# A change to a kernel

A Trainium2 kernel in raw Bass. Each change is traced through the code before it is run; then its result is given, and at the end why.

## The inputs

From the reference program:

~~~python
D_MODEL = 1024
BATCH = 1
SEQ = 256
DEPTH = 1
RET_HEADS = 8
RET_HEAD_DIM = 64
RET_WIDTH = RET_HEADS * RET_HEAD_DIM
RET_CHUNK = 128
MLA_HEADS = 8
MLA_NOPE_DIM = 64
MLA_ROPE_DIM = 32
MLA_V_DIM = 64
MLA_Q_RANK = 256
MLA_KV_RANK = 128
MLA_WIDTH = MLA_HEADS * MLA_V_DIM
MIX_WIDTH = RET_WIDTH + MLA_WIDTH
IN_WIDTH = 4 * RET_WIDTH + MLA_Q_RANK + MLA_KV_RANK + MLA_ROPE_DIM
D_FF = 2816
CONV_WIDTH = 3
Q_BLOCK = 128
ROPE_BASE = 10000.0
EPS = 1e-6
ATTN_GROUPS = ((128, 1), (512, 4), (2048, 16))
ATTN_HEADS_PER_GROUP = 8
ATTN_HEAD_DIM = 64
ATTN_BLOCK = 128
N_ATTN_HEADS = len(ATTN_GROUPS) * ATTN_HEADS_PER_GROUP
ATTN_QKV_WIDTH = 3 * N_ATTN_HEADS * ATTN_HEAD_DIM
ATTN_OUT = ATTN_HEADS_PER_GROUP * ATTN_HEAD_DIM
GLA_HEADS = 4
GLA_DK = D_MODEL // 2
GLA_DV = D_MODEL
GLA_HK = GLA_DK // GLA_HEADS
GLA_HV = GLA_DV // GLA_HEADS
GLA_GATE_RANK = 16
GLA_TAU = 16.0
GLA_CHUNK = 64
D_FF_2 = 4 * D_MODEL
N_BRANCHES = 2
D_IN = sum(_IN_SIZES)
def setup_inputs(seed=0):
    out = dict(first_inputs(seed))
    for name, value in second_inputs(seed + 1).items():
        if name != "x":
            out[name + "_2"] = value
    return out
def setup_inputs(seed=0):
    import zlib
    import numpy as np
    out = dict(_drawn_inputs(seed))
    spreads = {}
    factors = {'ret_gn_w': 5.306,
     'mla_q_norm_w': 8.0,
     'mla_kv_norm_w': 8.0,
     'ffn_norm_w': 3.346,
     'conv_b': 6.606,
     'norm1_g_2': 3.893,
     'attn_q_norm_g_2': 8.0,
     'attn_k_norm_g_2': 8.0,
     'gla_gate_bias_2': 4.11,
     'gla_out_norm_g_2': 8.0,
     'branch_gate_bias_2': 4.026,
     'norm2_g_2': 3.252}
    for name, (base, spread) in spreads.items():
        noise = np.random.default_rng([zlib.crc32(name.encode()), seed]).standard_normal(out[name].shape)
        drawn = base * np.exp(spread * noise) if base else spread * noise
        out[name] = __import__('jax').numpy.asarray(drawn.astype(out[name].dtype))
    for name, factor in factors.items():
        out[name] = (out[name] * factor).astype(out[name].dtype)
    return out
~~~

## The kernel

This version passes the check below. Parts that the changes do not touch are left out, as marked.

~~~python
from collections import namedtuple
from contextlib import ExitStack
import numpy as np
import concourse.bass as bass
from concourse import mybir
P = 128
F32 = mybir.dt.float32
F32R = mybir.dt.float32r
I32 = mybir.dt.int32
ALU = mybir.AluOpType
ACT = mybir.ActivationFunctionType
AX = mybir.AxisListType
TOKENS, D = 256, 1024
TT = TOKENS // P
KT = D // P
EPS = 1e-6
RAW, RING = 3, 4
HALF = 1024
RH, RD = 8, 64
RW = RH * RD
# ... lines 21 to 41 left out
for _name, _n in (("attn_norm_w", 8), ("ffn_norm_w", 8), ("norm1_g_2", 8), ("norm2_g_2", 8),
                  ("branch_gate_bias_2", 16), ("ret_gn_w", 4), ("ones", 4), ("mla_q_norm_w", 2), ("mla_kv_norm_w", 1),
# ... lines 44 to 54 left out
C_DIL = C_DECAY + RH * 3 * P
C_LEVEL = C_DIL + 8 * P
C_END = C_LEVEL + (LEVELS + 1) * P
def constants():
# ... lines 59 to 66 left out
    for h in range(RH):
        log_gamma = np.log1p(-(2.0 ** (-5.0 - h)))
        for n, shift in enumerate((0, P, 0)):
            d = shift + i[None, :] - i[:, None]
            at = C_DECAY + (3 * h + n) * P
            t[:, at:at + P] = np.where(d >= 0, np.exp(log_gamma * np.maximum(d, 0)), 0) * RD ** -0.5
# ... lines 73 to 102 left out
def slab_table(w):
    def rows(x, k0, k1, c0, c1):
        return x[k0 * P:k1 * P, c0:c1].rearrange("(k p) c -> p k c", p=P)
    def chunk(x, c0, c1):
        return [(rows(x, k, k + 4, c0, c1), 2 * (c1 - c0), 0) for k in (0, 4)]
# ... lines 108 to 138 left out
SEMAPHORES = (
    "x_in first_x0 first_x1 first_x2 first_x3 first_w0 first_w1 first_w2 act_warm pe_warm ident_in pos_in consts_in vecs_in fw_in gate_up_in levels_in dil_in out_stored "
    "hi_done lo_done mm_done acc_free0 acc_free1 "
# ... lines 142 to 147 left out
    "ret_centred ret_sq ret_y mixed_turned mixed_hi mixed_lo "
# ... lines 149 to 158 left out
def two_blocks_kernel(nc, w, consts, out):
    with ExitStack() as ctx:
        def sb(name, shape, dt=F32):
            return ctx.enter_context(nc.sbuf_tensor(name, shape, dt))
        bank = ctx.enter_context(nc.psum_tensor("bank", [P, 8, 512], F32))
# ... lines 164 to 184 left out
        a_hi, a_lo = a_both[:, 0], a_both[:, 1]
# ... lines 186 to 199 left out
        def column(name, k=0):
            r = VEC[name][0] + k
            return vec[:, r:r + 1]
# ... lines 203 to 214 left out
        decay = area(9408, RH, 3 * P)
        q_pe = area(12480, TT, MH, PE_D)
        ret_w = area(12992, RH, 3 * P)
        ret_out = area(12992, TT, RW)
# ... lines 219 to 225 left out
        rqT = area(21696, RH // 2, TOKENS)
        rkT = area(22720, RH // 2, TOKENS)
# ... lines 228 to 230 left out
        rope_tmp = area(0, 2, RH * RD // 2)
# ... lines 232 to 283 left out
        def turn(dst, src, rows=P):
            return nc.tensor.transpose(dst, src, ident[0:rows, 0:rows])
        block = ctx.enter_context(nc.Block())
        @block.sync
        def _(sp):
            def load_slab(slot, m, dst, src):
                if not isinstance(m, int) or m >= RAW:
                    sp.wait_ge(s.lo_done, m * 2 - 2 * RAW + 2)
                sp.dma_start(dst, src).then_inc(raw_in[slot], 16)
# ... lines 293 to 316 left out
            sp.dma_start(decay, consts[:, C_DECAY:C_DIL].rearrange("p (h c) -> p h c", h=RH)).then_inc(s.consts_in, 16)
            sp.dma_start(gain_row, w.ffn_norm_row.rearrange("(o d) -> o d", o=1).to_broadcast([P, D])).then_inc(s.gain_in, 16)
# ... lines 319 to 338 left out
            sp.dma_start(fw, w.final_norm_w.rearrange("(o d) -> o d", o=1).to_broadcast([P, D])).then_inc(s.fw_in, 16)
# ... lines 340 to 380 left out
        def _(pe):
            def passes(dst, l_hi, l_lo, r_hi, r_lo, start, stop):
                nc.tensor.matmul(dst, l_hi, r_hi, start=start, stop=False)
                nc.tensor.matmul(dst, l_hi, r_lo, start=False, stop=False)
                return nc.tensor.matmul(dst, l_lo, r_hi, start=False, stop=stop)
            LAST = "last"
            def half_rows(n, width, k0, kn, lhs, accs, first, last, ready=None, i=None):
                q = n % RING
                pe.wait_ge(s.lo_done, n + 1 if i is None else i * 12 + n + 1)
                for k in range(kn):
                    if ready:
                        ready(k0 + k)
                    for a in range(TT):
                        for acc, c0, c1 in accs[a]:
                            at = k * width
                            ins = passes(acc, lhs[0][:, k0 + k, a * P:(a + 1) * P], lhs[1][:, k0 + k, a * P:(a + 1) * P],
                                         w_hi[:, q, at + c0:at + c1], w_lo[:, q, at + c0:at + c1],
                                         first and k == 0, last and k == kn - 1)
                ins.then_inc(s.mm_done, 1)
            def last_halves(n, width, ks, kn, lhs, accs, ready=None):
                pe.wait_ge(s.lo_done, n + 2)
                for a in range(TT):
                    for e in range(2):
                        q = (n + e) % RING
                        for k in range(kn):
# ... lines 406 to 408 left out
                            for acc, c0, c1 in accs[a]:
                                at = k * width
                                ins = passes(acc, l_hi, l_lo, w_hi[:, q, at + c0:at + c1], w_lo[:, q, at + c0:at + c1],
# ... lines 412 to 423 left out
            def half_columns(n, kn, c, dst, lhs, i=None, ready=None):
                q = n % RING
                pe.wait_ge(s.lo_done, n + 1 if i is None else i * 12 + n + 1)
                for t in range(c):
                    for k in range(kn):
# ... lines 429 to 432 left out
                        ins = passes(dst[:, t * TOKENS:(t + 1) * TOKENS], wh, wl, lhs[0][:, k, :], lhs[1][:, k, :],
                                     k == 0, k == kn - 1)
                ins.then_inc(s.mm_done, 1)
            def wide_columns(n, acc, i=None, ready=None, src=h_both, ks=range(KT)):
                q = n % RING
                pe.wait_ge(s.lo_done, n + 1 if i is None else i * 12 + n + 1)
                for k in ks:
                    if ready:
                        ready(k)
                    nc.tensor.matmul(acc.rearrange("p (o t) -> p o t", o=2), w_hi[:, q, k * P:(k + 1) * P], src[:, :, k, :],
                                     start=k == 0, stop=False)
                    ins = nc.tensor.matmul(acc[:, 0:TOKENS], w_lo[:, q, k * P:(k + 1) * P], src[:, 0, k, :],
# ... lines 445 to 447 left out
            def turn_x(src, added, banks=(4, 5, 6, 7)):
                for a in range(TT):
                    added(a)
                    for k in range(KT):
                        ins = turn(bank[:, banks[k // 2], k % 2 * TOKENS + a * P:k % 2 * TOKENS + (a + 1) * P],
# ... lines 453 to 455 left out
            def turn_tiles(count, src, done, banks=(4, 5, 6, 7), free=None):
                for k in range(count):
                    b = banks[k // 2]
                    if k % 2 == 0 and free:
                        free(k // 2)
                    for a in range(TT):
                        at = k % 2 * TOKENS + a * P
                        ins = turn(bank[:, b, at:at + P], src(a, k))
                    if k % 2 == 1 or k == count - 1:
                        ins.then_inc(done, 1)
            h, al = (h_hi, h_lo), (a_hi, a_lo)
# ... lines 467 to 477 left out
            turn_tiles(3, lambda a, k: proj[:, a, 2048 + k * P:2176 + k * P], s.latents_turned)
# ... lines 479 to 481 left out
            for a in range(TT):
                for k in range(2):
                    q = (10 + k) % RING
                    ins = passes(bank[:, 6, a * 256:(a + 1) * 256], a_hi[:, k, a * P:(a + 1) * P],
                                 a_lo[:, k, a * P:(a + 1) * P], w_hi[:, q, 512:768], w_lo[:, q, 512:768], k == 0, k == 1)
            ins.then_inc(s.uq_pe_done, 1)
            pe.wait_ge(s.acc_free1, 1)
            for j in range(MH // 2):
                for k in range(2):
                    q = (10 + k) % RING
                    ins = passes(bank[:, 2 + j // 2, j % 2 * TOKENS:(j % 2 + 1) * TOKENS], w_hi[:, q, j * P:(j + 1) * P],
                                 w_lo[:, q, j * P:(j + 1) * P], a_hi[:, k, :], a_lo[:, k, :], k == 0, k == 1)
            ins.then_inc(s.mm_done, 2)
            pe.wait_ge(s.lo_done, 13)
            for j in range(MH // 2):
                q = 12 % RING
                ins = passes(bank[:, 4 + j // 2, j % 2 * TOKENS:(j % 2 + 1) * TOKENS], w_hi[:, q, j * P:(j + 1) * P],
                             w_lo[:, q, j * P:(j + 1) * P], a_hi[:, 2, :], a_lo[:, 2, :], True, True)
# ... lines 500 to 505 left out
            for g in range(2):
                for a in range(TT):
                    turn(bank[:, 2, g * TOKENS + a * P:g * TOKENS + (a + 1) * P],
                         q_pe[:, a, 4 * g:4 * g + 4, :].rearrange("p h c -> p (h c)"))
            for o in range(2):
                for a in range(TT):
                    ins = turn(bank[:, 3, o * TOKENS + a * P:o * TOKENS + (a + 1) * P],
# ... lines 513 to 524 left out
            def fill_units(count):
                for _ in range(count):
# ... lines 527 to 551 left out
            def mla_turn(hd):
# ... lines 553 to 557 left out
                for n in range(3):
                    ins = turn(bank[:, 6, n * P:(n + 1) * P], sT[:, hd // 2 % 2, hd % 2, n * P:(n + 1) * P])
                ins.then_inc(s.mla_turned, 1)
            def mla_value(j):
# ... lines 562 to 570 left out
                for a in range(TT):
                    for e in range(2):
                        at = 32 + 4 * j + 2 * e + a
                        ins = nc.tensor.matmul(bank[e * MV:(e + 1) * MV, 7, TOKENS + a * P:TOKENS + (a + 1) * P],
                                               st[:, at:at + 1].to_broadcast([P, MV]), ident[:], start=True, stop=True)
                ins.then_inc(s.mla_pv, 1)
            def ret_score(j):
# ... lines 578 to 581 left out
                for part in range(2):
                    for e in range(2):
                        r = e * RD
                        q_, k_ = rqT[r:r + RD, j, :], rkT[r:r + RD, j, :]
# ... lines 586 to 594 left out
            for j in range(MH // 2):
                fill_units(2 if j == 0 else 1)
                mla_turn(2 * j)
                if j == 2:
                    pe.wait_ge(s.acc_free1, 4)
                    pe.wait_ge(s.ret_roped, 1)
                    turn_tiles(4, lambda a, k: proj[:, a, k * P:(k + 1) * P], s.ret_q_turned, (2, 3))
# ... lines 602 to 607 left out
                if j == 2:
                    pe.wait_ge(s.ret_qT, 1)
                    pe.wait_ge(s.ret_roped, 2)
                    turn_tiles(4, lambda a, k: proj[:, a, 512 + k * P:640 + k * P], s.ret_k_turned, (2, 3))
                if j == 3:
                    ret_score(1)
                fill_units(1)
                if j == 3:
                    ret_score(2)
                mla_value(j)
                if j + 1 < MH // 2:
                    fill_units(1)
            ret_score(3)
            pe.wait_ge(s.mla_masked, MH)
            for hd in range(RH):
                pe.wait_ge(s.ret_masked, hd + 1)
                v = [proj[:, a, 1024 + hd * RD:1024 + (hd + 1) * RD] for a in range(TT)]
                o = [bank[:, 4 + hd // 4, a * 256 + hd % 4 * RD:a * 256 + (hd % 4 + 1) * RD] for a in range(TT)]
                w_ = ret_w[:, hd, :]
                for n, (a, t) in enumerate(((0, 0), (1, 0), (1, 1))):
                    for e in range(2):
                        q0 = e * P // 2
                        ins = nc.tensor.matmul(o[a][q0:q0 + P // 2], w_[:, n * P + q0:n * P + q0 + P // 2], v[t],
                                               start=t == 0, stop=t == a)
                ins.then_inc(s.ret_o_head, 1)
            pe.wait_ge(s.acc_free0, 5)
            for i in range(8):
                if i < 4:
# ... lines 636 to 647 stand in the diff
                    ins = turn(bank[:, 4 + 2 * a + half, k % 4 * P:(k % 4 + 1) * P], xn[:, a, k * P:(k + 1) * P])
                ins.then_inc(s.x_turned, 1)
            pe.wait_ge(s.lo_done, 32)
            for a in range(TT):
                for k in range(4):
                    q, at = (30 + k // 2) % RING, k % 2 * 512
                    if a == 1 and k == LOW_AT:
                        turn_half(0, 0)
                        turn_half(1, 0)
                    ins = passes(out_bank(C_OUT + 1, a), a_hi[:, k, a * P:(a + 1) * P], a_lo[:, k, a * P:(a + 1) * P],
                                 w_hi[:, q, at:at + 512], w_lo[:, q, at:at + 512], False, k == 3)
                ins.then_inc((s.tile_done, s.mm_done)[a], a + 1)
            turn_half(0, 1)
            def up_part(n, acc, ks):
                q = n % RING
                pe.wait_ge(s.lo_done, n + 1)
                for k in ks:
                    ins = passes(acc[:, 0:TOKENS], w_hi[:, q, k * P:(k + 1) * P], w_lo[:, q, k * P:(k + 1) * P],
                                 h_hi[:, k, :], h_lo[:, k, :], k == 0, k == KT - 1)
                if k == KT - 1:
                    ins.then_inc(s.mm_done, 1)
            def ff1_up(n, e, i=None, j0=None, ready=None):
# ... lines 670 to 674 left out
            down_banks = [[(bank[:, 4 + 2 * a + b, :], 512 * b, 512 * b + 512) for b in range(2)] for a in range(TT)]
            def ff_down(n, at, first, last, act, i=None, lhs=al):
                act()
                for k in range(2):
                    half_rows(n + k, 1024, at + k, 1, lhs, down_banks, first and k == 0, last and k == 1, None, i)
# ... lines 680 to 692 left out
            for a in range(TT):
                ins = nc.tensor.matmul(bank[:, 3, a * P:(a + 1) * P], st[:, 2 + a:3 + a].to_broadcast([P, P]), ident[:],
                                       start=True, stop=True)
            ins.then_inc(s.ffn_row, 1)
            up_part(n1 + 2, bank[:, 2, :], high)
            pe.wait_ge(s.ffn_row_in, 1)
            up_part(n1 + 3, bank[:, 3, :], range(KT))
            for f in range(4):
                if f % 2 == 0:
                    pe.wait_ge(s.ffn_summed, f // 2 + 1)
                up_part(n1 + 4 + f, bank[:, f, :], range(KT))
            pe.wait_ge(s.ffn_scaled, 2)
            ff_down(n1 + 8, 0, True, False, lambda: pe.wait_ge(s.act_lo_done, 1))
            ff1_up(n1 + 10, 0, None, 2, lambda k: pe.wait_ge(s.ffn_lo_done, k // 4 + 1) if k % 4 == 0 else None)
            ff_down(n1 + 14, 2, False, False, lambda: pe.wait_ge(s.act_lo_done, 2))
            with pe.Fori(1, CH1 // 2 - 1) as i:
                ff1_up(n1 + 4, 1, i, 1)
                ff_down(n1 + 8, 0, False, False, lambda: pe.wait_ge(s.act_lo_done, i * 2 + 1), i)
                ff1_up(n1 + 10, 0, i, 2)
                ff_down(n1 + 14, 2, False, False, lambda: pe.wait_ge(s.act_lo_done, i * 2 + 2), i)
            n, last = 2 * M_FF1_LATE, 2 * (CH1 // 2 - 1)
# ... lines 714 to 730 stand in the diff
                pe.wait_ge(s.x_tiles, 2 + a)
                for half in range(2):
                    for k in range(4):
                        ins = turn(bank[:, 4 * a + half, k * P:(k + 1) * P], x[:, a, (4 * half + k) * P:(4 * half + k + 1) * P])
# ... lines 735 to 743 stand in the diff
            pe.wait_ge(s.acc_free1, 5)
# ... lines 745 to 756 stand in the diff
                                     w_hi[:, q, k * 512:(k + 1) * 512], w_lo[:, q, k * 512:(k + 1) * 512], t == 0, t == KT - 1)
                    if a == 1:
                        ins.then_inc(s.mm_done, 1)
            chunk_rows(n2 + 4, C_GLA + 1, 512, h)
            pe.wait_ge(s.acc_free1, 6)
            pe.wait_ge(s.inverse_rms, 2)
            for f in range(2):
                q = (n2 + 8 + f) % RING
                pe.wait_ge(s.lo_done, n2 + 9 + f)
                for k in range(4):
                    ins = passes(bank[0:16, 2, 0:TOKENS], w_hi[:, q, k * 16:(k + 1) * 16], w_lo[:, q, k * 16:(k + 1) * 16],
                                 h_hi[:, 4 * f + k, :], h_lo[:, 4 * f + k, :], f == k == 0, f == 1 and k == 3)
                ins.then_inc(s.mm_done, 1)
            for a in range(TT):
                ins = nc.tensor.matmul(bank[0:16, 3, a * P:(a + 1) * P],
                                       st[:, 8 + a:9 + a].to_broadcast([P, 16]), ident[:], start=True, stop=True)
            ins.then_inc(s.pa_done, 1)
            chunk_rows(n2 + 10, C_GLA + 3, 512, h, halves=(0, 1))
            pe.wait_ge(s.acc_free1, 7)
            pe.wait_ge(s.gate_up_in, 16)
            for hd in range(GH):
# ... lines 778 to 780 left out
            turn_tiles(4, lambda a, k: gqk[:, 0, a, k * P:(k + 1) * P], s.gla_turned, (4, 5))
# ... lines 782 to 784 left out
            turn_tiles(4, lambda a, k: gqk[:, 1, a, k * P:(k + 1) * P], s.gla_turned, (6, 7))
            chunk_rows(n2 + 14, C_GLA + 4, 512, h)
            pe.wait_ge(s.gla_qT, 1)
            for a in range(TT):
                ins = nc.tensor.matmul(bank[:, 4, a * P:(a + 1) * P],
                                       st[:, 8 + a:9 + a].to_broadcast([P, P]), ident[:], start=True, stop=True)
# ... lines 791 to 795 left out
            def turn_heads(t):
# ... lines 797 to 802 left out
                turn_tiles(4, lambda a, k: a_tok[:, t % 3, a, k * P:(k + 1) * P], s.att_turned, (6, 7))
# ... lines 804 to 849 left out
            def fill(parts):
                for _ in range(parts):
# ... lines 852 to 854 left out
                    if part == 0:
# ... lines 856 to 858 left out
                        elif f % 2 == 0 and j >= 2:
                            pe.wait_ge(s.gate_free, j - 1)
                    acc = bank[:, 2 + j % 2, f % 2 * TOKENS:(f % 2 + 1) * TOKENS]
                    for k in (2 * part, 2 * part + 1):
                        wh, wl = w_hi[:, n % RING, k * P:(k + 1) * P], w_lo[:, n % RING, k * P:(k + 1) * P]
                        ins = passes(acc, wh, wl, h_hi[:, k, :], h_lo[:, k, :], k == 0, k == KT - 1)
                    if part == 3:
                        ins.then_inc(s.mm_done, 1)
            def att_score(v):
# ... lines 868 to 871 left out
                elif v >= 2:
# ... lines 873 to 881 left out
            def att_turn(u):
# ... lines 883 to 885 left out
                for b in range(4):
                    ins = turn(bank[:, 6, b * P:(b + 1) * P], p[:, u % 2, b * P:(b + 1) * P])
# ... lines 888 to 903 left out
            for v in range(AH):
# ... lines 905 to 907 left out
                if v + 1 == AH:
                    pe.wait_ge(s.gla_ready, 1)
                    pe.wait_ge(s.att_masked, 2 * AH)
                    turn_tiles(4, lambda a, k: go[:, a, k * P:(k + 1) * P], s.go_turned, (4, 5))
                fill(3)
                if v + 1 == AH:
                    turn_tiles(4, lambda a, k: go[:, a, 512 + k * P:640 + k * P], s.go_turned, (0, 1))
# ... lines 915 to 919 left out
            oa_both, go_both = (a_hi, a_lo), (a_hi[:, 4:12, :], a_lo[:, 4:12, :])
# ... lines 921 to 936 left out
            def turn_last(a):
                pe.wait_ge((s.x_tiles, s.acc_free0)[a], (4, 16)[a])
                for k in range(4):
                    ins = turn(bank[:, 6 + a, k * P:(k + 1) * P], x[:, a, (4 + k) * P:(5 + k) * P])
# ... lines 941 to 943 left out
            turn_tiles(4, lambda a, k: x[:, a, k * P:(k + 1) * P], s.x_turned, (4, 5))
# ... lines 945 to 980 left out
            last_halves(2 * M_END - 2, 1024, (0, 1), 1, h, down_banks)
        @block.scalar
        def _(act):
# ... lines 984 to 988 left out
            def split_hi(n, size, cols, i=None):
# ... lines 990 to 992 left out
                elif half == 0 or n == 3:
                    landed = 16 * (m // RAW + (m % RAW > 0))
                    act.wait_ge(raw_in[m % RAW], landed if i is None else i * 32 + landed)
                if i is not None or n >= RING:
                    act.wait_ge(s.mm_done, n - RING + 1 if i is None else i * 12 + n - RING + 1)
                dst = w_hi[:, n % RING, 0:size]
                if cols:
                    dst = dst.rearrange("p (k c) -> p k c", c=cols // 2)
                nc.scalar.copy(dst, raw_half(m % RAW, half, size, cols)).then_inc(s.hi_done, 1)
            def hi(*ns, i=None):
                for n in ns:
                    _, size, cols = table[n // 2] if n // 2 in table else (None, HALF, ffn_columns(n // 2))
                    split_hi(n, size, cols, i)
            def evacuate(dst, src, c, mm, func=ACT.Copy, rms=None):
                act.wait_ge(s.mm_done, mm)
                if rms is None:
                    ins = nc.scalar.activation(dst, src, func)
                else:
                    for a in range(TT):
                        ins = nc.scalar.activation(dst[:, a], src[:, a], func, scale=st[:, rms + a:rms + a + 1])
                ins.then_inc(acc_free[c % 2], 1)
            def mean_squares():
                for a in range(TT):
# ... lines 1016 to 1028 stand in the diff
            nc.scalar.copy(st[:, 95:96], st[:, 94:95])
            for q in range(4):
                if q > 0:
                    act.wait_ge(first_x[q], 16)
                    for k in (2 * q, 2 * q + 1):
                        ins = nc.scalar.activation(h_hi[:, k, :], xT[:, k, :], ACT.Copy, scale=gain0[:, k:k + 1])
                    ins.then_inc(s.h_hi_done, 1)
                hi(q)
            hi(4, 5)
            act.wait_ge(s.x_in, 16)
            mean_squares()
            hi(6, 7, 8)
            act.wait_ge(s.inverse_rms, 1)
            evacuate(proj[:, :, 2048:2464], pair(0, 416), 0, 4, rms=2)
            act.wait_ge(s.acc_free0, 1)
            for a in range(TT):
                nc.scalar.activation(xn[:, a, 0:QR], proj[:, a, 2048:2304], ACT.Square, scale=QR ** -0.5,
                                     accum_out=st[:, 4 + a:5 + a])
            for a in range(TT):
                ins = nc.scalar.activation(xn[:, a, QR:QR + KVR], proj[:, a, 2304:2432], ACT.Square,
                                           scale=KVR ** -0.5, accum_out=st[:, 6 + a:7 + a])
            ins.then_inc(s.ssq, 1)
# ... lines 1051 to 1053 left out
            turned_hi(a_hi, 0, 3, s.latents_turned, 0,
                      lambda k: column("mla_q_norm_w", k) if k < 2 else column("mla_kv_norm_w"), s.latents_hi)
# ... lines 1056 to 1059 left out
            nc.scalar.activation(st[:, 95:96], column("ones"), ACT.Exp)
# ... lines 1061 to 1091 left out
            def out_hi_mla(j):
                act.wait_ge(s.mla_o, j + 1)
                nc.scalar.copy(a_hi[:, 4 + j, :], o_mla[:, j % 2, :]).then_inc(s.mla_hi, 1)
# ... lines 1095 to 1107 left out
            evacuate(proj[:, :, 1024:1536], pair(7), 7, 20, rms=2)
            inverse_rows(1)
            hi(23)
            out_hi_mla(1)
            mla_weights_back(4)
            act.wait_ge(s.ret_q_turned, 2)
            nc.scalar.copy(flat(rqT), flat(bank[:, 2:4, :])).then_inc(s.ret_qT, 1)
            hi(24)
            mla_weights_back(5)
            weights(3)
            act.wait_ge(s.ret_k_turned, 2)
            nc.scalar.copy(flat(rkT), flat(bank[:, 2:4, :])).then_inc(s.ret_kT, 1)
            inverse_rows(2)
            hi(25)
            out_hi_mla(2)
            mla_weights_back(6)
            hi(26)
            mla_weights_back(7)
            inverse_rows(3)
            evacuate(proj[:, :, 1536:2048], pair(8), 8, 24, ACT.Silu, rms=2)
            out_hi_mla(3)
            hi(27)
# ... lines 1130 to 1136 stand in the diff
                return nc.scalar.activation(squares[:, 2 * a + half, :], x[:, a, cols], ACT.Square, scale=D ** -0.5,
                                            accum_out=st[:, at:at + 1])
            def ffn_hi(a, half):
                act.wait_ge(s.x_turned, 2 * half + a + 1)
                nc.scalar.copy(h_hi[:, 4 * half:4 * half + 4, a * P:(a + 1) * P],
                               bank[:, 4 + 2 * a + half, :].rearrange("p (k t) -> p k t", t=P)).then_inc(s.h_hi_done, 1)
            hi(33)
            act.wait_ge(s.acc_free0, 6)
            half_squares(0, 0)
            half_squares(1, 0)
            ffn_hi(0, 0)
            ffn_hi(1, 0)
            hi(34)
            ffn_hi(0, 1)
            act.wait_ge(s.x_tiles, 1)
            half_squares(0, 1)
            act.wait_ge(s.acc_free1, 5)
            half_squares(1, 1).then_inc(s.ssq, 1)
            ffn_hi(1, 1)
            hi(35, 36)
            act.wait_ge(s.ffn_row, 1)
            nc.scalar.copy(rms_row, bank[:, 3, 0:TOKENS]).then_inc(s.ffn_row_in, 1)
# ... lines 1159 to 1177 left out
            def ff1_chunk(j, e, mm, split1, split2, split3):
# ... lines 1179 to 1191 left out
                nc.scalar.copy(flat(a_hi[:, 2 * e:2 * e + 2, :]), act1[:, e, :]).then_inc(s.act_hi_done, 1)
# ... lines 1193 to 1212 left out
            def act_hi(chunk, e, at):
                act.wait_ge(s.act_ready, chunk + 1)
                nc.scalar.copy(flat(a_hi[:, at:at + 2, :]), act1[:, e, :]).then_inc(s.act_hi_done, 1)
# ... lines 1216 to 1235 left out
            def in2_hi(a, half):
                act.wait_ge(s.x_turned, 4 + 2 * a + half + 1)
                for k in range(4):
                    t = 4 * half + k
                    ins = nc.scalar.activation(h_hi[:, t, a * P:(a + 1) * P], bank[:, 4 * a + half, k * P:(k + 1) * P], ACT.Copy,
                                               scale=column("norm1_g_2", t))
# ... lines 1242 to 1271 left out
            for hd in range(GH):
                ins = nc.scalar.activation(z[:, hd * TOKENS:(hd + 1) * TOKENS],
                                           bank[:, 6 + hd // 2, hd % 2 * TOKENS:(hd % 2 + 1) * TOKENS], ACT.Identity,
                                           bias=column("gla_gate_bias_2", hd))
# ... lines 1276 to 1290 left out
            def heads_out(t):
                nth = t // 3 * 2 + t % 3
                act.wait_ge(s.att_turned, 2 * nth + 2)
                dst = (aqT, akT)[t % 3][:, t // 3 * 4:t // 3 * 4 + 4, :]
                nc.scalar.activation(dst.rearrange("p (b k) t -> p b (k t)", b=2), bank[:, 6:8, :], ACT.Copy,
                                     scale=column(("attn_q_norm_g_2", "attn_k_norm_g_2")[t % 3])).then_inc(s.att_T, 1)
            for t in range(3 * AG + 2):
# ... lines 1298 to 1306 left out
                else:
                    dst = av[:, :, g * 512:g * 512 + 512] if part == 2 else a_tok[:, part]
                    act.wait_ge(s.row_taken, 1)
                    evacuate(dst, pair(C_ATT + t), C_ATT + t, n + 4, rms=12)
# ... lines 1311 to 1333 left out
            def gate(g):
                act.wait_ge(s.gate_free, 2 * g + 2)
                for k in range(4 * g, 4 * g + 4):
                    out_ = gates[k // KT][:, k % KT, :]
                    ins = nc.scalar.activation(out_, out_, ACT.Sigmoid, bias=column("branch_gate_bias_2", k))
# ... lines 1339 to 1344 left out
            def out_hi(a):
                act.wait_ge(s.att_pv, 4 * a + 4)
                nc.scalar.copy(a_hi[:, 0:4, :].rearrange("p k (t o) -> p k t o", o=TT)[:, :, :, a],
# ... lines 1348 to 1364 left out
            turned_hi(a_hi, 4, 4, s.go_turned, 0, lambda k: column("gla_out_norm_g_2", k % 2), s.go_hi)
            turned_hi(a_hi, 8, 4, s.go_turned, 2, lambda k: column("gla_out_norm_g_2", k % 2), s.go_hi, (0, 1))
# ... lines 1367 to 1369 left out
            def mixed_hi(q):
# ... lines 1371 to 1380 left out
            mixed_hi(0)
            hi(n + 10)
            mixed_hi(1)
            hi(n + 11, n + 12, n + 13)
            mixed_hi(2)
            hi(n + 14, n + 15)
            mixed_hi(3)
            hi(*range(n + 16, n + 20))
            hi(n + 20)
            turned_hi(h2_hi, 0, 4, s.x_turned, 8, lambda k: column("norm2_g_2", k), s.h_hi_done)
            hi(n + 21)
            def last_hi(a):
                act.wait_ge(s.x_turned, 11 + a)
                for k in range(4):
                    ins = nc.scalar.activation(h2_hi[:, 4 + k, a * P:(a + 1) * P], bank[:, 6 + a, k * P:(k + 1) * P], ACT.Copy,
                                               scale=column("norm2_g_2", 4 + k))
# ... lines 1397 to 1424 left out
        def _(dve):
# ... lines 1426 to 1430 left out
            def lo(*ns, i=None):
                for n in ns:
                    _, size, cols = table[n // 2] if n // 2 in table else (None, HALF, ffn_columns(n // 2))
                    dve.wait_ge(s.hi_done, n + 1 if i is None else i * 12 + n + 1)
                    dst, h = w_lo[:, n % RING, 0:size], w_hi[:, n % RING, 0:size].bitcast(F32)
                    if cols:
                        dst = dst.rearrange("p (k c) -> p k c", c=cols // 2)
                        h = h.rearrange("p (k c) -> p k c", c=cols // 2)
                    nc.vector.tensor_tensor(dst, raw_half(n // 2 % RAW, n % 2, size, cols), h, ALU.subtract).then_inc(
                        s.lo_done, 1)
            def root_guess(v, src, y, t):
                link(nc.vector.tensor_scalar(v, src, EPS, None, ALU.add))
                link(nc.vector.tensor_scalar(t.bitcast(I32), v.bitcast(I32), 1, None, ALU.arith_shift_right))
                return nc.vector.tensor_scalar(y.bitcast(I32), t.bitcast(I32), -1, ROOT_GUESS, ALU.mult, ALU.add)
            def inverse_root(v, src=None, done=None, count=None):
                n = v.shape[1]
                y, t = newton[:, 0, 0:n], newton[:, 1, 0:n]
                link(root_guess(v, v if src is None else src, y, t))
                for step in range(3):
                    link(nc.vector.scalar_tensor_tensor(t, y, -0.5, v, ALU.mult, ALU.mult))
                    link(nc.vector.tensor_tensor(t, t, y, ALU.mult))
                    ins = nc.vector.scalar_tensor_tensor(y if step < 2 else v, t, 1.5, y, ALU.add, ALU.mult)
                    if step < 2 or done is None:
                        link(ins)
# ... lines 1455 to 1468 stand in the diff
                x1, x2 = t[:, a, :, 0:half], t[:, a, :, half:width]
                cos, sin = [angle[:, f, a, lane:lane + half].rearrange("p (o f) -> p o f", o=1).to_broadcast(
                    [P, heads, half]) for f in range(2)]
                t1, t2 = [rope_tmp[:, f, 0:heads * half].rearrange("p (h f) -> p h f", f=half) for f in range(2)]
                nc.vector.tensor_tensor(t1, x1, sin, ALU.mult)
                nc.vector.tensor_tensor(t2, x2, sin, ALU.mult)
                nc.vector.tensor_tensor(x1, x1, cos, ALU.mult)
                link(nc.vector.tensor_tensor(x2, x2, cos, ALU.mult))
                nc.vector.tensor_tensor(x1, x1, t2, ALU.subtract)
                return nc.vector.tensor_tensor(x2, x2, t1, ALU.add)
            nc.vector.memset(warm, 0.0).then_inc(s.pe_warm, 1)
            nc.vector.memset(st[:, 94:95], 0.0).then_inc(s.act_warm, 1)
            for q in range(4):
                if q == 0:
                    dve.wait_ge(s.first_x0, 16)
                    for k in range(2):
                        ins = nc.vector.tensor_scalar(h_hi[:, k, :], xT[:, k, :], gain0[:, k:k + 1], None, ALU.mult)
                    link(ins)
                else:
                    dve.wait_ge(s.h_hi_done, q)
                for k in (2 * q, 2 * q + 1):
                    ins = nc.vector.scalar_tensor_tensor(h_lo[:, k, :], xT[:, k, :], gain0[:, k:k + 1],
# ... lines 1491 to 1496 left out
            nc.vector.tensor_scalar(column("attn_q_norm_g_2"), column("attn_q_norm_g_2"), -AD ** -0.5, None, ALU.mult)
# ... lines 1498 to 1526 left out
            turned_lo(a_lo, a_hi, 0, 3, s.latents_hi, 0,
                      lambda k: column("mla_q_norm_w", k) if k < 2 else column("mla_kv_norm_w"), s.latents_lo)
# ... lines 1529 to 1534 left out
            nc.vector.tensor_copy(k_slots[:, :, 0::2, :], key_pe.to_broadcast([P, TT, 3, PE_D]))
            lo(12, 13)
            ret_q, ret_k = [proj[:, :, c:c + 512].rearrange("p a (h c) -> p a h c", c=RD) for c in (0, 512)]
# ... lines 1538 to 1542 left out
            link(rotate(ret_q, RH, RD, 0, 0))
            lo(16)
            rotate(ret_q, RH, RD, 0, 1).then_inc(s.ret_roped, 1)
# ... lines 1546 to 1567 left out
            def out_lo_mla(j):
                dve.wait_ge(s.mla_hi, j + 1)
                nc.vector.tensor_tensor(a_lo[:, 4 + j, :], o_mla[:, j % 2, :], a_hi[:, 4 + j, :].bitcast(F32),
# ... lines 1571 to 1582 left out
            link(rotate(ret_k, RH, RD, 0, 0))
# ... lines 1584 to 1590 left out
            rotate(ret_k, RH, RD, 0, 1).then_inc(s.ret_roped, 1)
# ... lines 1592 to 1608 left out
            out_lo_mla(3)
            oh = proj[:, :, 0:512].rearrange("p a (h c) -> p a h c", c=RD)
            mean = st[:, 48:64].rearrange("p (a h o) -> p a h o", a=2, o=1)
            var = st[:, 64:80].rearrange("p (a h o) -> p a h o", a=2, o=1)
            summed = [bank[:, 4 + r, :].rearrange("p (a h c) -> p a h c", a=2, c=RD) for r in range(2)]
            for r in range(2):
                if r == 1:
                    lo(27)
                dve.wait_ge(s.ret_o_head, 4 * r + 4)
                link(nc.vector.tensor_reduce(st[:, 48:64].rearrange("p (a h) -> p a h", a=2)[:, :, 4 * r:4 * r + 4],
                                             summed[r], AX.X, ALU.add))
            link(nc.vector.tensor_scalar(st[:, 48:64], st[:, 48:64], -1.0 / RD, None, ALU.mult))
            for r in range(2):
                ins = nc.vector.tensor_tensor(oh[:, :, 4 * r:4 * r + 4, :], summed[r],
                                              mean[:, :, 4 * r:4 * r + 4].to_broadcast([P, TT, 4, RD]), ALU.add)
            ins.then_inc(s.ret_centred, 1)
            dve.wait_ge(s.ret_centred, 1)
            dve.wait_ge(s.acc_free0, 5)
            nc.vector.tensor_tensor(ret_out, proj[:, :, 0:512], proj[:, :, 1536:2048], ALU.mult)
            dve.wait_ge(s.ret_sq, 1)
            link(nc.vector.tensor_reduce(st[:, 64:80].rearrange("p (a h) -> p a h", a=2),
                                         xn[:, :, 0:512].rearrange("p a (h c) -> p a h c", c=RD), AX.X, ALU.add))
# ... lines 1631 to 1640 stand in the diff
                xc = x[:, :, 512 * (c - first):512 * (c - first) + 512]
                nc.vector.tensor_tensor(xc, pair(c), xc, ALU.add).then_inc(acc_free[c % 2], 1)
            def add_tile(c, first, a, count, done):
                dve.wait_ge((s.tile_done, s.mm_done)[a], count)
                xc = x[:, a, 512 * (c - first):512 * (c - first) + 512]
                nc.vector.tensor_tensor(xc, out_bank(c, a) if first == C_OUT else pair(c)[:, a], xc, ALU.add).then_inc(done, 1)
            def gained(a, half):
                cols = slice(half * 512, half * 512 + 512)
                nc.vector.tensor_tensor(xn[:, a, cols], x[:, a, cols], gain_row[:, cols], ALU.mult).then_inc(s.x_scaled, 1)
            def ffn_lo(a, half):
                dve.wait_ge(s.h_hi_done, 3 + 2 * half + a + 1)
                ks, ts = slice(4 * half, 4 * half + 4), slice(a * P, (a + 1) * P)
                nc.vector.tensor_tensor(h_lo[:, ks, ts], bank[:, 4 + 2 * a + half, :].rearrange("p (k t) -> p k t", t=P),
                                        h_hi[:, ks, ts].bitcast(F32), ALU.subtract).then_inc(s.h_lo_done, 1)
            lo(32)
            dve.wait_ge(s.mm_done, 30)
            nc.vector.tensor_tensor(x[:, :, 0:512], bank[:, 0:2], x[:, :, 0:512], ALU.add).then_inc(s.acc_free0, 1)
            dve.wait_ge(s.gain_in, 16)
            dve.wait_ge(s.acc_free0, 6)
            gained(0, 0)
            gained(1, 0)
            add_tile(C_OUT + 1, C_OUT, 0, 1, s.x_tiles)
# ... lines 1663 to 1678 left out
            def rescale(half):
                nc.vector.tensor_tensor(scaled[:, half].rearrange("p a (k t) -> p a k t", t=P),
                                        bank[:, 4 + half:8:2].rearrange("p a (k t) -> p a k t", t=P),
                                        rows.to_broadcast([P, TT, 4, P]), ALU.mult).then_inc(s.ffn_scaled, 1)
# ... lines 1683 to 1690 left out
            def up_sum(j, e, v):
                if isinstance(j, int) and j < 2:
                    dve.wait_ge(s.mm_done, 2 * M_FF1 + 4 * j + 2 * v + 2)
                    nc.vector.tensor_tensor(up1[:, v, e, :].rearrange("p (f a t) -> p f a t", f=2, a=TT),
                                            bank[:, 2 * v:2 * v + 2, 0:TOKENS].rearrange("p f (a t) -> p f a t", a=TT),
                                            rms_row.rearrange("p (o a t) -> p o a t", o=1, a=TT).to_broadcast([P, 2, TT, P]),
# ... lines 1697 to 1714 left out
            def ff1_chunk(j, e, split1, split2, split3):
# ... lines 1716 to 1725 left out
                nc.vector.tensor_tensor(flat(a_lo[:, 2 * e:2 * e + 2, :]), act1[:, e, :],
                                        flat(a_hi[:, 2 * e:2 * e + 2, :]).bitcast(F32), ALU.subtract).then_inc(
# ... lines 1728 to 1748 left out
            def act_lo(chunk, e, at):
                dve.wait_ge(s.act_hi_done, chunk + 1)
                nc.vector.tensor_tensor(flat(a_lo[:, at:at + 2, :]), act1[:, e, :], flat(a_hi[:, at:at + 2, :]).bitcast(F32),
# ... lines 1752 to 1772 left out
            def add_down(nth, mm, done, inverse_ms=None, tiles=range(TT)):
                for a in tiles:
# ... lines 1775 to 1780 left out
                    ins.then_inc(done, 1)
            def in2_lo(a, half):
                dve.wait_ge(s.h_hi_done, 7 + 2 * a + half + 1)
                for k in range(4):
                    t = 4 * half + k
                    ins = nc.vector.scalar_tensor_tensor(
                        h_lo[:, t, a * P:(a + 1) * P], bank[:, 4 * a + half, k * P:(k + 1) * P], column("norm1_g_2", t),
# ... lines 1788 to 1828 left out
            def level_distance(t):
                b = 2 * P if t == 0 else 2 << (LEVELS - t)
                r, d = [v.rearrange("p (n t) -> p n t", t=b) for v in (run, z)]
                middle = r[:, :, b // 2 - 1:b // 2].to_broadcast([P, GH * TOKENS // b, b // 2])
# ... lines 1833 to 1838 left out
            def over_rms(t):
                dve.wait_ge(s.root_found, 2 * (t // 3) + t % 3 + 1)
                r = st[:, 48:64].rearrange("p (a h o) -> p a h o", a=2, o=1)
                for a in range(TT):
                    v = a_tok[:, t % 3, a, :].rearrange("p (h c) -> p h c", c=AD)
                    ins = nc.vector.tensor_tensor(v, v, r[:, a].to_broadcast([P, AH, AD]), ALU.mult)
                ins.then_inc(s.att_scaled, 1)
            dve.wait_ge(s.levels_in, 16)
            for t in range(3 * AG + 2):
# ... lines 1848 to 1876 left out
                elif 2 <= t <= 9:
                    lv = LEVELS if t == 9 else LEVELS - t + 1
                    mask = levels[:, lv:lv + 1, :].bitcast(I32).to_broadcast([P, 8, P])
# ... lines 1880 to 1887 left out
            def out_lo(a):
                dve.wait_ge(s.oa_hi, a + 1)
                o_hi, o_lo = [v[:, 0:4, :].rearrange("p k (t o) -> p k t o", o=TT)[:, :, :, a] for v in (a_hi, a_lo)]
                nc.vector.tensor_tensor(o_lo, bank[:, 7, :].rearrange("p (k t) -> p k t", k=4), o_hi.bitcast(F32),
                                        ALU.subtract).then_inc(s.oa_lo, 1)
            def gate_scaled(j):
                dve.wait_ge(s.mm_done, 2 * M_GATE + 2 * j + 2)
                nc.vector.tensor_tensor(gates[j // 4][:, j % 4 * 2:j % 4 * 2 + 2, :],
                                        bank[:, 2 + j % 2, :].rearrange("p (k t) -> p k t", k=2),
                                        r_row.rearrange("p (o t) -> p o t", o=1).to_broadcast([P, 2, TOKENS]),
# ... lines 1898 to 1938 left out
            turned_lo(a_lo, a_hi, 4, 4, s.go_hi, 0, lambda k: column("gla_out_norm_g_2", k % 2), s.go_lo)
            turned_lo(a_lo, a_hi, 8, 4, s.go_hi, 2, lambda k: column("gla_out_norm_g_2", k % 2), s.go_lo, (0, 1))
# ... lines 1941 to 1969 left out
            turned_lo(h2_lo, h2_hi, 0, 4, s.h_hi_done, 11, lambda k: column("norm2_g_2", k), s.h_lo_done)
            lo(n + 21)
            add_tile(C_OUT2 + 1, C_OUT2, 0, 3, s.x_tiles)
            def last_lo(a):
                dve.wait_ge(s.h_hi_done, 14 + a)
                for k in range(4):
                    out_ = h2_lo[:, 4 + k, a * P:(a + 1) * P]
                    ins = nc.vector.scalar_tensor_tensor(out_, bank[:, 6 + a, k * P:(k + 1) * P], column("norm2_g_2", 4 + k),
# ... lines 1978 to 2012 left out
def kernel(**inputs):
# ... lines 2014 to 2021 left out
    turned = np.asarray(inputs["x"])[0].T.reshape(KT, P, TOKENS).transpose(1, 0, 2).reshape(P, KT * TOKENS)
# ... lines 2023 to 2026 left out
    laid_out = {"ffn_norm_row": np.asarray(inputs["ffn_norm_w"]).reshape(-1), "w_uq": parted(uq, [0, 2, 1, 3, 4, 6, 5, 7]), "w_ukv": parted(ukv), "x_turned": np.concatenate([vectors["attn_norm_w"].reshape(KT, P).T, turned], axis=1),
# ... lines 2028 to 2039 left out
~~~

## The check

Each version is built for the chip and then run in the instruction-level simulator with its race detector on. The run must end, and the outputs must be finite and agree with the reference within bounds. A version can fail by a data race, a semaphore race, a deadlock, NaN or inf, wrong values, a read of memory that it has not written, or a refusal by the build. The simulator fills memory that was never written with NaN and refuses most reads of bytes that still belong to an earlier tile. The race detector takes semaphore waits and drains, with what follows from them, as order. Queue order serves between TensorE's matmuls and transposes, except in the row-tile case below; on another engine it does not order a compute instruction's write after an earlier compute instruction's read, whatever the distance. It also counts as data races, when nothing orders them, two engines on one PSUM bank and 32-partition quadrant, reads included; two matmuls from different row tiles of one tiling mode into one bank and quadrant; and two Pool instructions in which different Q7 cores both read or both write the same 16 partitions, the cores being counted from each operand's start partition. A wait on an engine's compute instruction covers its earlier compute instructions. Most reads of SBUF or PSUM bytes last written under another tensor's name are refused, padding included.

## Change 1, to the kernel above

~~~diff
--- before.py
+++ after.py
@@ -636,12 +636,17 @@
                     pe.wait_ge(s.mla_lo, i + 1)
                 if i == 7:
                     pe.wait_ge(s.mla_o, MH // 2)
-                    pe.wait_ge(s.ret_y, 1)
-                    turn_tiles(4, lambda a, k: ret_out[:, a, k * P:(k + 1) * P], s.mixed_turned, (6, 7))
+                    for a in range(TT):
+                        pe.wait_ge(s.ret_y, a + 1)
+                        for k in range(4):
+                            at = k % 2 * TOKENS + a * P
+                            ins = turn(bank[:, 6 + k // 2, at:at + P], ret_out[:, a, k * P:(k + 1) * P])
+                            if a == 1 and k % 2 == 1:
+                                ins.then_inc(s.mixed_turned, 1)
                 unit(24 + i // 2, i % 2, 4 + i % 4, C_OUT + (i < 4), al, i % 4 == 0, False)
             for e in range(2):
                 half_rows(28 + e, 512, 2 * e, 2, al, [[(out_bank(C_OUT, a), 0, 512)] for a in range(TT)], False, e == 1,
-                          lambda k: pe.wait_ge(s.mixed_lo, k // 2 + 1) if k % 2 == 0 else None)
+                          lambda k: pe.wait_ge(s.mixed_lo, k + 1))
             def turn_half(a, half):
                 pe.wait_ge(s.x_scaled, 2 * half + a + 1)
                 for k in range(4 * half, 4 * half + 4):
@@ -714,17 +719,17 @@
             ff1_up(n, 1, None, last + 1)
             ff1_up(n + 4, 0, None, last + 2)
             ff_down(n + 8, 0, False, False, lambda: pe.wait_ge(s.act_lo_done, CH1 - 2))
-            def down_tile(a, n, at, final):
-                for k in range(2):
+            def down_tile(a, n, at, final, parts=((0, (0, 1)), (1, (0, 1)))):
+                for k, columns in parts:
                     q = (n + k) % RING
                     if a == 0:
                         pe.wait_ge(s.lo_done, n + k + 1)
-                    for acc, c0, c1 in down_banks[a]:
+                    for acc, c0, c1 in [down_banks[a][b] for b in columns]:
                         ins = passes(acc, a_hi[:, at + k, a * P:(a + 1) * P], a_lo[:, at + k, a * P:(a + 1) * P],
                                      w_hi[:, q, c0:c1], w_lo[:, q, c0:c1], False, final and k == 1)
-                    if a == 1:
+                    if a == 1 and 1 in columns:
                         ins.then_inc(s.mm_done, 1)
-                    elif final and k == 1:
+                    elif a == 0 and final and k == 1:
                         ins.then_inc(s.tile_done, 1)
             n2 = 2 * M_IN2
             def turn_tile(a):
@@ -735,9 +740,10 @@
                     ins.then_inc(s.x_turned, 1)
             pe.wait_ge(s.act_lo_done, CH1 - 1)
             down_tile(0, n + 10, 2, False)
+            down_tile(1, n + 10, 2, False, ((0, (0,)),))
             pe.wait_ge(s.act_lo_done, CH1)
             down_tile(0, n + 12, 4, True)
-            down_tile(1, n + 10, 2, False)
+            down_tile(1, n + 10, 2, False, ((0, (1,)), (1, (0, 1))))
             pe.wait_ge(s.ffn_summed, 2 * CH1)
             turn_tile(0)
             down_tile(1, n + 12, 4, True)
@@ -745,12 +751,12 @@
             for a in range(TT):
                 for e in range(4):
                     q = (n2 + e) % RING
+                    if a == 0 and e == 2:
+                        turn_tile(1)
                     if a == 0:
                         pe.wait_ge(s.lo_done, n2 + e + 1)
                     if e % 2 == 0:
                         pe.wait_ge(s.h_lo_done, 8 + 2 * a + e // 2 + 1)
-                    if a == 0 and e == 2:
-                        turn_tile(1)
                     for k in range(2):
                         t = 2 * e + k
                         ins = passes(pair(C_GLA)[:, a], h_hi[:, t, a * P:(a + 1) * P], h_lo[:, t, a * P:(a + 1) * P],
@@ -1016,13 +1022,13 @@
                     ins = nc.scalar.activation(xn[:, a, :], x[:, a, :], ACT.Square, scale=D ** -0.5,
                                                accum_out=st[:, a:a + 1])
                 ins.then_inc(s.ssq, 1)
-            def turned_hi(dst, at, count, turned, before, gain, done, banks=(4, 5, 6, 7)):
+            def turned_hi(dst, at, count, turned, before, gain, done, banks=(4, 5, 6, 7), each=False):
                 for k in range(count):
                     if k % 2 == 0:
                         act.wait_ge(turned, before + k // 2 + 1)
                     ins = nc.scalar.activation(dst[:, at + k, :], bank[:, banks[k // 2], k % 2 * 256:k % 2 * 256 + 256],
                                                ACT.Copy, scale=gain(k))
-                    if k % 2 == 1 or k == count - 1:
+                    if each or k % 2 == 1 or k == count - 1:
                         ins.then_inc(done, 1)
             nc.scalar.dma_start(vec[:], w.vectors).then_inc(s.vecs_in, 16)
             act.wait_ge(s.act_warm, 1)
@@ -1130,7 +1136,7 @@
             act.wait_ge(s.ret_centred, 1)
             nc.scalar.activation(xn[:, :, 0:512], proj[:, :, 0:512], ACT.Square, scale=RD ** -0.5).then_inc(s.ret_sq, 1)
             hi(28, 29, 30)
-            turned_hi(a_hi, 0, 4, s.mixed_turned, 0, lambda k: column("ret_gn_w", k), s.mixed_hi, (6, 7))
+            turned_hi(a_hi, 0, 4, s.mixed_turned, 0, lambda k: column("ret_gn_w", k), s.mixed_hi, (6, 7), True)
             hi(31, 32)
             def half_squares(a, half):
                 cols, at = slice(half * 512, half * 512 + 512), a + 10 * half
@@ -1455,14 +1461,16 @@
                 if done is not None:
                     ins.then_inc(done, 1)
                     dve.wait_ge(done, count)
-            def turned_lo(dst, dst_hi, at, count, hi_done, before, gain, done, banks=(4, 5, 6, 7)):
+            def turned_lo(dst, dst_hi, at, count, hi_done, before, gain, done, banks=(4, 5, 6, 7), each=False):
                 for k in range(count):
-                    if k % 2 == 0:
+                    if each:
+                        dve.wait_ge(hi_done, before + k + 1)
+                    elif k % 2 == 0:
                         dve.wait_ge(hi_done, before + k // 2 + 1)
                     ins = nc.vector.scalar_tensor_tensor(
                         dst[:, at + k, :], bank[:, banks[k // 2], k % 2 * 256:k % 2 * 256 + 256], gain(k),
                         dst_hi[:, at + k, :].bitcast(F32), ALU.mult, ALU.subtract)
-                    if k % 2 == 1 or k == count - 1:
+                    if each or k % 2 == 1 or k == count - 1:
                         ins.then_inc(done, 1)
             def rotate(t, heads, width, lane, a):
                 half = width // 2
@@ -1631,10 +1639,9 @@
             inverse_root(st[:, 64:80])
             for a in range(TT):
                 y = ret_out[:, a, :].rearrange("p (h c) -> p h c", c=RD)
-                ins = nc.vector.tensor_tensor(y, y, var[:, a].to_broadcast([P, RH, RD]), ALU.mult)
-            ins.then_inc(s.ret_y, 1)
+                nc.vector.tensor_tensor(y, y, var[:, a].to_broadcast([P, RH, RD]), ALU.mult).then_inc(s.ret_y, 1)
             lo(28)
-            turned_lo(a_lo, a_hi, 0, 4, s.mixed_hi, 0, lambda k: column("ret_gn_w", k), s.mixed_lo, (6, 7))
+            turned_lo(a_lo, a_hi, 0, 4, s.mixed_hi, 0, lambda k: column("ret_gn_w", k), s.mixed_lo, (6, 7), True)
             lo(29, 30, 31)
             def add_chunk(c, first, mm):
                 dve.wait_ge(s.mm_done, mm)
~~~

### Trace

1. The hunks in order.
- H1 (PE): `turn_tiles` of `ret_out` becomes a loop with `a` outside, `k` inside; waits `ret_y >= a+1`; writes banks 6, 7; increments `mixed_turned` at a=1, k=1 and k=3. The `half_rows` ready wait becomes `mixed_lo >= k+1` for every k.
- H2 (PE): `down_tile` gains `parts`; conditions on `mm_done` and `tile_done` change.
- H3 (PE): tile 1 of slab n+10 is split; part (k=0, column 0) moves ahead of the wait `act_lo_done >= CH1`; bank 6.
- H4 (PE): `turn_tile(1)` moves above the `lo_done` and `h_lo_done` waits at a=0, e=2; banks 4, 5.
- H5 (ACT): `turned_hi` gains `each`, one increment of `done` per k.
- H6 (ACT): the `mixed_hi` call passes `each=True`, banks (6, 7).
- H7 (DVE): `turned_lo` gains `each`: wait `hi_done >= before+k+1` and one increment per k.
- H8 (DVE): `ret_y` incremented once per tile; the `mixed_lo` call passes `each=True`.

2. H1 and H8, `ret_y`. DVE scales `ret_out[:, 0, :]` (ret_y = 1), then `ret_out[:, 1, :]` (ret_y = 2). PE waits for 1 and reads only tile 0 while DVE writes tile 1: disjoint bytes. PE waits for 2 before tile 1. The banks' earlier users are still covered by `pe.wait_ge(s.mla_o, MH // 2)`, which stays in front. No other printed line waits on `ret_y`.

3. H1, addresses. a=0: k=0 bank 6 columns 0:128, k=1 bank 6 256:384, k=2 bank 7 0:128, k=3 bank 7 256:384. a=1: the same banks at 128:256 and 384:512. These are the addresses `turn_tiles` produced. `mixed_turned` = 1 fires on (a=1, k=1); all four bank 6 writes come at or before it in the PE queue, and a wait on an engine's compute instruction covers its earlier compute instructions. After it PE writes only bank 7 (k=2, 3), while ACT may read bank 6. `mixed_turned` = 2 fires on the last bank 7 write. Total 2, as ACT's waits `before + k // 2 + 1` = 1, 2 expect. Nothing collides here.

4. H5 to H7, the pairing of ACT and DVE on banks 6 and 7. ACT runs:
- k=0: wait `mixed_turned >= 1`; read bank 6, columns 0:256; `mixed_hi` = 1.
- k=1: no wait; read bank 6, columns 256:512; `mixed_hi` = 2.
- k=2: wait `mixed_turned >= 2`; read bank 7, 0:256; `mixed_hi` = 3.
- k=3: no wait; read bank 7, 256:512; `mixed_hi` = 4.

DVE runs, after `lo(28)`:
- k=0: `dve.wait_ge(hi_done, before + k + 1)` = 1; read bank 6, 0:256.
- k=1: wait 2; read bank 6, 256:512.
- k=2: wait 3; read bank 7, 0:256.
- k=3: wait 4; read bank 7, 256:512.

Both operands are `bank[:, banks[k // 2], k % 2 * 256:k % 2 * 256 + 256]`, all 128 partitions, so all four quadrants.

5. Question: is DVE's k=0 read of bank 6 ordered against ACT's k=1 read of bank 6? Before the change, DVE's k=0 wait for `mixed_hi >= 1` was met by the increment on ACT's k=1 instruction, so both ACT reads of bank 6 had finished. Now the value 1 comes from ACT's k=0 instruction, which covers only itself and earlier ones.
- Order from ACT k=1 to DVE k=0 by another path: DVE's earlier wait is `lo(28)`, `hi_done >= 29`, met by `hi(28, 29, 30)`, which stands before `turned_hi` in ACT's program. Nothing DVE waits on before k=0 follows ACT's k=1.
- Order from DVE k=0 to ACT k=1: ACT has no wait between its k=0 and k=1 instructions, and everything before its k=0 precedes DVE's k=0 through `mixed_hi`.

The pair is unordered. The Trainium skill, "PSUM — Partial Sum Buffer", states that a ScalarE read and a VectorE read on one bank and quadrant collide even on disjoint columns. The check counts two engines on one bank and quadrant as a data race, reads included. This is a data race on every schedule. The same pair recurs on bank 7: DVE k=2 (wait 3) against ACT k=3.

6. H1, `mixed_lo`. DVE increments 1..4. `half_rows` calls `ready(k0 + k)`: e=0 gives k=0, 1, waits 1, 2; e=1 gives 2, 3, waits 3, 4. Each wait covers `a_lo[:, k]` and, through `mixed_hi`, `a_hi[:, k]`. All four values are reachable. `out_bank` is left out; whether these matmuls write bank 6 or 7 while DVE still reads there cannot be read from the printed lines. These matmuls come after DVE k=0 in any case.

7. Deadlock around the mixed stage? ACT's `hi(28, 29, 30)` needs `mm_done >= 27` at most, as before; DVE's `lo(28)` needs `hi(28)` only; PE's `half_rows(28)` needs `lo_done >= 29`. `half_rows(29)` needs `lo(29)`, which follows `turned_lo`, which needs only ACT and the transposes. No cycle forms.

8. H2 and H3, counts. Calls in order: (0, n+10) no increments; (1, n+10, k=0, column 0): `1 in columns` false and `a == 0` false, none; (0, n+12, final): `tile_done` once at k=1; (1, n+10): k=0 column 1 increments `mm_done`, k=1 increments again; (1, n+12) twice. Total four `mm_done` and one `tile_done`, as before. The increment for slab n+10 follows both its column parts, so the ring slot is released after its last reader.

9. H3, the moved matmuls. They read slot (n+10) % RING, waited by tile 0's `lo_done >= n+11`, and `a_hi[:, 2]`, `a_lo[:, 2]`, covered by `act_lo_done >= CH1 - 1`, which tile 0 uses for the same row. They accumulate into bank 6 with start False, as the preceding `ff_down(n + 8, ...)` did under weaker waits. Each of banks 6 and 7 receives its terms in the former order. Closed by those two waits.

10. H4. `turn_tile(1)` keeps `pe.wait_ge(s.x_tiles, 2 + a)` = 3 and writes banks 4, 5. It loses `lo_done >= n2+3` and `h_lo_done >= 10`. The latter covers `in2_lo(0, 1)`, which reads bank 1, not 4 or 5. Banks 4, 5 held tile 0's down sum; `turn_tile(0)` waited `x_tiles >= 2`, the addition that reads them by the visible pattern, though the body of `add_down` is left out. Moving a wait later on PE adds no cycle unless `x_tiles` = 3 needs later PE work; the matmuls of e=2 already followed it. No fault shows, and this stage comes long after step 5.

11. Weighing. No new operand, space or name appears, so the build should accept the kernel. Semaphore totals match their waits in steps 2, 3, 6 and 8. The first fault met is step 5: ACT's read of bank 6 columns 256:512 unordered with DVE's read of bank 6 columns 0:256, certain on every schedule, repeated on bank 7. The forecast is a data race by PSUM bank conflict.

Verdict before the run: it fails with a data race (chance of passing: 4 in 100).

### Result

The version failed with a data race.

~~~text
PsumBankConflict: PSUM bank conflict (core 0): DVE READ(bank) and the earlier Activation READ(bank) both use PSUM bank 6, partitions 0-31, and nothing orders them: the earlier instruction is Activation instruction #103 and engine DVE is only synchronized with Activation instructions through #102.
Prior Instruction I-4965 : ACT Activation out=[dt.float32r@a_both_set+256:[[6144, 128], [1, 256]]] in=[dt.float32@bank_set+3328:[[4096, 128], [1, 256]], 0, dt.float32@vec_set+49:[[251, 128], [1, 1]], 0] func=ActivationFunctionType.Copy  update:S[mixed_hi]++1
Current Instruction I-6369 : DVE TensorScalarPtr wait:S[mixed_hi]>=1 out=[dt.float32r@a_both_set+3072:[[6144, 128], [1, 256]]] in=[dt.float32@bank_set+3072:[[4096, 128], [1, 256]], dt.float32@vec_set+48:[[251, 128], [1, 1]], dt.float32@a_both_set:[[6144, 128], [1, 256]]] op0=AluOpType.mult reverse0=False op1=AluOpType.subtract reverse1=False apply_transpose=False is_tensor_scalar_addr=False is_scalar_tensor_tensor=True is_tensor_tensor_scan=False negate_second_output=False  update:S[mixed_lo]++1
~~~

## Trying a fix

Step 5 already found this: Activation #103, which reads bank 6 from element 256, is the k=1 read; DVE waits mixed_hi>=1, synchronized only through #102, the k=0 read. DVE must wait for both reads of each bank, which also mends k=2 against k=3 on bank 7.

~~~diff
--- before.py
+++ after.py
@@ -1465,5 +1465,5 @@
                 for k in range(count):
                     if each:
-                        dve.wait_ge(hi_done, before + k + 1)
+                        dve.wait_ge(hi_done, before + min(k // 2 * 2 + 2, count))
                     elif k % 2 == 0:
                         dve.wait_ge(hi_done, before + k // 2 + 1)
~~~

DVE now waits for 2, 2, 4, 4, so its reads of banks 6 and 7 follow both ACT reads of that bank. ACT gives four increments without waiting on DVE, so no cycle forms. mixed_lo still counts to 4. PE may start after DVE k=0; the printed sum of bank[:, 0:2] makes banks 0 and 1 its likely outputs. The left-out body of add_down, on which H4 rests, is the main remaining risk. Chance of passing: 88 in 100.

The patched version passed the check.

The run confirms that with waits 2, 2, 4, 4 nothing is left unordered on banks 6 and 7; the patched version was not run on a chip. The patch cures the fault. It gives up the overlap of DVE's first read of each bank with ACT's second, and the `mixed_hi` increments at k=0 and k=2 now release no DVE wait by themselves: they only count towards 2 and 4. The finer `mixed_lo` stays. What the forecast says of `add_down` and of banks 0 and 1 rests partly on left-out lines.

## Why change 1 failed

The rule is the check's: two engines on one bank and quadrant race, reads included. The Trainium skill, "PSUM — Partial Sum Buffer", agrees: ScalarE and VectorE reads of one bank and quadrant raise a collision error and mostly return wrong data. Before the change the first `mixed_hi` increment stood on k=1, after both ACT reads of bank 6. On a chip the data read would be at risk whenever the two reads overlap in time (not run).

The trace in hindsight. Step 5 decided it: it named the pair of reads and why the old increment protected it. One remark is found false: step 6 said that the banks of the `half_rows` matmuls cannot be read from the printed lines. After `dve.wait_ge(s.mm_done, 30)`, the count that `half_rows(29)` completes, DVE adds `bank[:, 0:2]` to `x[:, :, 0:512]`, so those sums lie in banks 0 and 1, not 6 or 7. Step 9 took the waits of `ff_down(n + 8, ...)`, and step 10 guessed that `add_down`, whose body is partly left out, reads banks 4 and 5. The failing run stopped before these stages. The patched version keeps the `down_tile` split, the moved `turn_tile(1)` and the `ret_y` and `mixed_lo` waits, which settles steps 2 and 8 to 10 for the simulator only. There too nothing orders the matmuls freed by `mixed_lo >= 1` after DVE's k=1 read of bank 6, and it passed, which agrees with banks 0 and 1.

To carry over. When a hand-off from ScalarE to VectorE is made finer, from one increment per PSUM bank to one per part of a bank, list the bank and quadrants each instruction reads and check that waits order each of the producer's reads there against each of the consumer's, in one direction or the other. Disjoint columns do not separate two engines in one bank and quadrant; separate banks or separate quadrants do, and so does a consumer's wait that covers all of the producer's reads of that bank and quadrant.
